# A change to a kernel

A Trainium2 kernel in raw Bass for eight cores. Each change is traced through the code before it is run; then its result is given, and at the end why.

## The inputs

From the reference program:

~~~python
D_MODEL = 1024
BATCH = 4
SEQ = 8192
DEPTH = 1
HEAD_DIM = 64
ATTN_HEADS = 8
KV_HEADS = 2
Q_PER_KV = ATTN_HEADS // KV_HEADS
WINDOW = 128
BLOCK = 128
ATTN_WIDTH = ATTN_HEADS * HEAD_DIM
KV_WIDTH = KV_HEADS * HEAD_DIM
POOL_WINDOWS = (2, 4, 8, 16)
POOL_GROUPS = len(POOL_WINDOWS)
POOL_WIDTH = D_MODEL - ATTN_WIDTH
POOL_GROUP_DIM = POOL_WIDTH // POOL_GROUPS
MIX_WIDTH = ATTN_WIDTH + POOL_WIDTH
IN_WIDTH = ATTN_WIDTH + 2 * KV_WIDTH + POOL_WIDTH
D_FF = ((8 * D_MODEL // 3 + 127) // 128) * 128
N_MOD = 9
ALPHA = (2.0 * DEPTH) ** 0.25
BETA = (8.0 * DEPTH) ** -0.25
LN_EPS = 1e-5
NEG_INF = -1e30
kernel_name = "hybrid_swa_sink_pool_macaron_deepnorm_adaln"
def setup_inputs(seed: int = 0) -> dict:
    key = jax.random.key(seed)
    ks = jax.random.split(key, 24)
    L, D, F = DEPTH, D_MODEL, D_FF
    nrm = lambda k, shape, s: jax.random.normal(k, shape, jnp.float32) * s
    col_scale = jnp.concatenate([
        jnp.ones((ATTN_WIDTH + KV_WIDTH,), jnp.float32),
        jnp.full((KV_WIDTH + POOL_WIDTH,), BETA, jnp.float32)])
    return {
        "x": nrm(ks[0], (BATCH, SEQ, D), 1.0),
        "c": nrm(ks[1], (BATCH, D), 1.0),
        "w_ada": nrm(ks[2], (L, D, N_MOD * D), 0.5 * D ** -0.5),
        "b_ada": nrm(ks[3], (L, N_MOD * D), 0.02),
        "ffn1_w_gate": nrm(ks[4], (L, D, F), D ** -0.5),
        "ffn1_w_up": nrm(ks[5], (L, D, F), BETA * D ** -0.5),
        "ffn1_w_down": nrm(ks[6], (L, F, D), BETA * F ** -0.5),
        "ln1_g": 1.0 + nrm(ks[7], (L, D), 0.02),
        "ln1_b": nrm(ks[8], (L, D), 0.02),
        "w_in": nrm(ks[9], (L, D, IN_WIDTH), D ** -0.5) * col_scale,
        "attn_sinks": nrm(ks[10], (L, ATTN_HEADS), 0.5),
        "pool_w_mix": nrm(ks[11], (L, POOL_GROUPS, POOL_GROUP_DIM, POOL_GROUP_DIM), POOL_GROUP_DIM ** -0.5),
        "pool_scale": 1.0 + nrm(ks[12], (L, POOL_WIDTH), 0.1),
        "w_out": nrm(ks[13], (L, MIX_WIDTH, D), BETA * MIX_WIDTH ** -0.5),
        "ln2_g": 1.0 + nrm(ks[14], (L, D), 0.02),
        "ln2_b": nrm(ks[15], (L, D), 0.02),
        "ffn2_w_gate": nrm(ks[16], (L, D, F), D ** -0.5),
        "ffn2_w_up": nrm(ks[17], (L, D, F), BETA * D ** -0.5),
        "ffn2_w_down": nrm(ks[18], (L, F, D), BETA * F ** -0.5),
        "ln3_g": 1.0 + nrm(ks[19], (L, D), 0.02),
        "ln3_b": nrm(ks[20], (L, D), 0.02),
    }
~~~

## The kernel

This version passes the check below. Parts that the changes do not touch are left out, as marked.

~~~python
import numpy as np
import ml_dtypes
from contextlib import ExitStack
import concourse.bass as bass
import concourse.mybir as mybir
from concourse.bass_utils import run_bass_kernel_spmd
F32 = mybir.dt.float32
BF16 = mybir.dt.bfloat16
U16 = mybir.dt.uint16
ALU = mybir.AluOpType
AF = mybir.ActivationFunctionType
AX = mybir.AxisListType
D = 1024
FF = 2816
NFC = 22
NGRP = 11
# ... lines 17 to 20 left out
ALPHA = 2.0 ** 0.25
LN_EPS = 1e-5
# ... lines 23 to 27 left out
    def __init__(self, name, lo=None, hi=None):
        self.name = name
        self.lo, self.hi = lo, hi
# ... lines 31 to 34 left out
class Op:
    __slots__ = ("eng", "fn", "reads", "writes", "dur", "dma", "nbytes", "waits", "lag", "soft")
    def __init__(self, eng, fn, reads=(), writes=(), dur=0.1, dma=None, nbytes=0, waits=(), lag=0.0):
        self.lag = lag
        self.soft = 0.0
        self.eng, self.fn, self.dur, self.dma, self.nbytes, self.waits = eng, fn, dur, dma, nbytes, waits
        self.reads, self.writes = reads, writes
class Prog:
# ... lines 43 to 53 left out
        self.bufs = []
    def new_sem(self, name):
        self.sems[name] = self.es.enter_context(self.nc.semaphore(name))
        self.dcnt[name] = 0
        return name
    def buf(self, name, lo=None, hi=None):
        b = Buf(name, lo, hi)
        if lo is not None:
            b.over = [o for o in self.bufs if o.lo < hi and lo < o.hi]
            for o in b.over:
                o.over = list(o.over) + [b]
            self.bufs.append(b)
        return b
    def needs(self, op):
        need = {}
        def add(ev):
            if ev is not None and need.get(ev[0], 0) < ev[1]:
                need[ev[0]] = ev[1]
# ... lines 72 to 98 left out
    def emit(self, op):
        t = self.start(op)
        eng = op.eng
# ... lines 102 to 104 left out
        for k, v in self.needs(op).items():
            if k == eng and eng == "pe":
                continue
            if self.waited[eng].get(k, 0) >= v:
                continue
            self.waited[eng][k] = v
            wl.append((k, v))
        if op.dma is not None:
            self.dcnt[op.dma] += 16
            ev = (op.dma, self.dcnt[op.dma])
            if eng == "pool":
                if len(self.sw) >= 16:
                    t = max(t, self.sw[-16])
                self.free_at[eng] = t + 0.9
            else:
# ... lines 120 to 126 stand in the diff
        else:
            self.cnt[eng] += 1
            ev = (eng, self.cnt[eng])
            self.free_at[eng] = t + op.dur
# ... lines 131 to 139 left out
    def flush(self, block):
        qs, sems = self.q, self.sems
        def mk(eng):
            def body(e):
                for wl, fn, ev in qs[eng]:
                    for k, v in wl:
                        e.wait_ge(sems[k], v)
                    ins = fn(e)
                    ins.then_inc(sems[ev[0]], 1 if ev[0] in ENG else 16)
# ... lines 149 to 154 left out
class Ring:
    gives = 0
    def __init__(self, items):
        self.free = list(items)
    def take(self):
        return self.free.pop(0) if self.free else None
    def give(self, x):
        self.free.append(x)
        Ring.gives += 1
class Sched:
    def __init__(self, P):
        self.P = P
        self.live = []
        self.flags = set()
        self.last = None
    def spawn(self, gen, prio):
        self.live.append([gen, None, prio])
        Ring.gives += 1
    def run(self):
        P = self.P
# ... lines 175 to 206 left out
                self.live.remove(s)
def build_program():
    nc = bass.Bass("TRN2", target_bir_lowering=False)
# ... lines 210 to 220 stand in the diff
    w_in = din("w_in_l", [8, 128, 1280])
    sinks_d = din("sinks_b", [128, 8])
    wmix_d = din("pool_w_mix", [4, 128, 128])
# ... lines 224 to 234 left out
    scr_wmo = nc.dram_tensor("scr_wmo", [128, 4, D], BF16).ap()
    scr_x1 = nc.dram_tensor("scr_x1", [TOK_IN, D], F32).ap()
    with ExitStack() as es:
        P = Prog(nc, es)
        S = Sched(P)
        flags = S.flags
        arena = es.enter_context(nc.sbuf_tensor("t_arena", [128, 207872 // 2], BF16))
        def view(lo, shape, dt=BF16):
# ... lines 243 to 245 left out
            nb = n * (4 if dt == F32 else 2)
# ... lines 247 to 254 left out
        class Tile:
            def __init__(self, name, lo, shape, dt=BF16):
                n = 1
                for s in shape:
                    n *= s
                self.ap = view(lo, shape, dt)
                self.buf = P.buf(name, lo, lo + n * (4 if dt == F32 else 2))
                self.name = name
                self.sem_name = None
                self.ring = None
            def sem(self):
                if self.sem_name is None:
                    self.sem_name = P.new_sem("d_" + self.name)
                return self.sem_name
        def sb(name, shape, dt=F32):
            return es.enter_context(nc.sbuf_tensor("t_" + name, list(shape), dt))
        G, W, A0, A1 = 0, 90112, 135168, 152064
        H0, H1, X0, N0, L0 = 168960, 175104, 181248, 193536, 199680
        ident = sb("ident_bf", [128, 128], BF16)
        masks = sb("masks", [128, 3, 128], BF16)
        negf = sb("negf", [128, 128])
        negsink = sb("negsink", [128, 8])
        sinkt = sb("sinkt", [128, 8])
# ... lines 278 to 295 stand in the diff
                self.f = ps[i]
                self.h = ps[i][:].bitcast(BF16)
                self.buf = P.buf(f"ps{i}")
                self.buf.one = True
        banks = [Bank(i) for i in range(8)]
        FB = Ring(banks[0:4])
        XB = Ring(banks[4:8])
        def take(ring):
            while True:
                x = ring.take()
                if x is not None:
                    return x
                yield None
        def until(*keys):
            while not all(k in flags for k in keys):
                yield None
# ... lines 312 to 314 left out
        XR = Ring(xs1)
        NR = Ring([Tile(f"n2b{i}", N0 + i * 2048, [1024]) for i in range(3)])
        def dmaq(eng, out, in_, tile_sem, reads=(), writes=(), nbytes=0, waits=()):
            return Op(eng, lambda e: e.dma_start(out=out, in_=in_), reads, writes, 0.1, tile_sem, nbytes, waits)
        def mm_n(n):
            return max(n / 2400.0, 0.065)
# ... lines 321 to 328 left out
        hTs = [HT("hT0", H0), HT("hT1", H1)]
        aTs = [AT("aT0", A0), AT("aT1", A1)]
        def ln_stats(src, B_src, eps):
            st, B_st = yield from take(st_ring)
# ... lines 333 to 339 left out
            yield Op("dve", lambda e: e.tensor_scalar(out=st[:, 15:16], in0=st[:, 12:13], scalar1=st[:, 14:15], scalar2=-1.0,
                                                      op0=ALU.mult, op1=ALU.mult), [B_st], [B_st], 0.21)
            return st, B_st
# ... lines 343 to 349 stand in the diff
            else:
                x = keep
            st, B_st = yield from ln_stats(x.ap, x.buf, LN_EPS)
            while not n2:
# ... lines 354 to 360 stand in the diff
            kc = kcs
            out, src = hT.ap[:, kc, 0:T], bk.h[:, j * 384:j * 384 + T]
            sc, bi = msc[:, 2 * mi + 1, kc:kc + 1], msc[:, 2 * mi, kc:kc + 1]
            rd = [bk.buf, B_msc[2 * mi], B_msc[2 * mi + 1]]
# ... lines 365 to 373 left out
        def transposes(n2s, hT, mi, tag, prio):
            T = len(n2s) * 128
            for r in range(4):
                bk = yield from take(XB)
                def tr(e, r=r, bk=bk):
                    for j in range(2):
                        for b, n2 in enumerate(n2s):
                            ins = e.transpose(out=bk.h[:, j * 384 + b * 128:j * 384 + (b + 1) * 128],
# ... lines 382 to 391 left out
        def load_block(dram, gb, rd=()):
            def mk(x):
                return dmaq("sp", x.ap, dram[gb * 128:(gb + 1) * 128, :], x.sem(), rd, [x.buf], 524288)
            return mk
        def take_n2(k, box):
# ... lines 397 to 401 left out
            Ring.gives += 1
            return n2s
        def pre_ffn1(t, hT, gate=()):
# ... lines 405 to 415 stand in the diff
            yield Op("act", lambda e: e.activation(out=sg[:, 0:T], in_=bg.f[:, 0:T], func=AF.Silu), [bg.buf], [B_sg], 0.19 + T / 1200)
            FB.give(bg)
            yield Op("dve", lambda e: e.tensor_tensor(out=aT.ap[:, fc, 0:T], in0=bu.f[:, 0:T], in1=sg[:, 0:T], op=ALU.mult),
# ... lines 419 to 422 left out
        def ffn_mm(bk, w, gu, s2, hT, T):
            def mm(e):
                for kc in range(8):
# ... lines 426 to 432 stand in the diff
                for q, (hT, aT) in enumerate(pairs):
                    bg = yield from take(FB)
                    yield ffn_mm(bg, w, 0, fc % 2, hT, 384)
                    bu = yield from take(FB)
                    yield ffn_mm(bu, w, 1, fc % 2, hT, 384)
                    S.spawn(silu_evac(fc, bg, bu, aT, 384, (tag, "aT", q, fc)), 0)
                if fc % 2 == 1:
                    flags.add((tag, "slot", fc // 2))
            flags.add((tag, "gu"))
        def ln_tail(x, lnt, eps, key, store=None):
            st, B_st = yield from ln_stats(x.ap, x.buf, eps)
            yield act_affine(x.ap, x.ap, st, [x.buf, B_st], [x.buf])
            st_ring.give((st, B_st))
# ... lines 446 to 461 left out
        def load_ln(lnt, i, gate=()):
            yield from until(*gate)
            for k, src in enumerate((lng_d[i], lnb_d[i])):
                yield dmaq("sp", lnt[k].ap, src.partition_broadcast(128), lnt[k].sem(), (), [lnt[k].buf], 524288)
        def add_evac(bk, x, h, key, ring=None):
# ... lines 467 to 470 left out
        def res_load(load, box, ring=None):
# ... lines 472 to 477 left out
        def down_first(aT):
            boxes = [[] for _ in range(3)]
            bks = []
# ... lines 481 to 483 left out
            for fc in range(NFC):
# ... lines 485 to 487 left out
                def mm(e, fc=fc):
                    for b in range(3):
                        for h in range(2):
                            ins = e.matmul(bks[2 * b + h][0].f[:], lhsT=aT.ap[:, fc, b * 128:(b + 1) * 128],
                                           rhs=wd1[fc].ap[:, h * 512:(h + 1) * 512], start=(fc == 0), stop=(fc == NFC - 1))
                    return ins
                yield Op("pe", mm, [aT.bufs[fc], wd1[fc].buf], [b[0].buf for b in bks], 6 * mm_n(512))
            for b in range(3):
# ... lines 496 to 499 left out
                def store(x, gb=b):
                    return dmaq("sp", scr_x1[gb * 128:(gb + 1) * 128, :], x.ap, x.sem(), [x.buf], [B_x1[gb]], 524288)
                S.spawn(after(ln_tail(boxes[b][0], ln1, EPS_POST, ("x1", b), store), ("ev1", 0, b, 0), ("ev1", 0, b, 1)), 1)
            flags.add(("S0", "down", 0))
        def down1(t, aT, tag):
            for b in range(3):
                gb = 3 * t + b
                box = []
                S.spawn(res_load(load_block(x_c, gb), box, XH if tag == "S9" and b == 1 else XR), 2)
                for h in range(2):
                    bk = yield from take(FB)
                    for part in range(2):
                        def mm(e, part=part, h=h, bk=bk, b=b):
                            for fc in range(part * 11, part * 11 + 11):
                                ins = e.matmul(bk.f[:], lhsT=aT.ap[:, fc, b * 128:(b + 1) * 128], rhs=wd1[fc].ap[:, h * 512:(h + 1) * 512],
                                               start=(fc == 0), stop=(fc == NFC - 1))
                            return ins
# ... lines 517 to 521 left out
                def store(x, gb=gb):
                    return dmaq("sp", scr_x1[gb * 128:(gb + 1) * 128, :], x.ap, x.sem(), [x.buf], [B_x1[gb]], 524288)
                S.spawn(after(ln_tail(box[0], ln1, EPS_POST, ("x1", gb), store), ("ev1", t, b, 0), ("ev1", t, b, 1)), 1)
# ... lines 525 to 633 stand in the diff
                if WST[k] < 0:
                    xs = x
                elif WST[k] in WST[:k]:
# ... lines 637 to 639 left out
            XR.give(xs)
            flags.add("wd1_all")
        def fold_one1(k, x):
# ... lines 643 to 659 stand in the diff
            yield dmaq("pool", wmixb.ap, wmix_d.rearrange("g c d -> c g d"), wmixb.sem(), (), [wmixb.buf], 262144)
            bk = yield from take(XB)
            def tr(e):
                for g in range(4):
                    ins = e.transpose(out=bk.h[:, g * 128:(g + 1) * 128], in_=wmixb.ap[:, g, :], identity=ident[:])
                return ins
            yield Op("pe", tr, [wmixb.buf, B_const], [bk.buf], 0.3)
            yield Op("act", lambda e: e.activation(out=wmixT.ap.rearrange("p g n -> p (g n)"), in_=bk.h[:, 0:512], func=AF.Copy),
                     [bk.buf], [wmixT.buf], 0.6)
            XB.give(bk)
# ... lines 670 to 712 stand in the diff
            flags.add(f"wd2_{ln}")
        d2_evs = {}
        lanes = [(P.buf(f"lane{i}"), P.new_sem(f"d_lane{i}")) for i in range(2)]
        def casts():
            yield from until(("S0", "down", 1))
            jobs = []
            for i in range(5):
                c = slice(i * 256, (i + 1) * 256)
                jobs.append((scr_win[:, :, c].rearrange("p k n -> k p n"), w_in[:, :, c], 1 << 20, None))
            for j in range(NGRP):
                jobs.append((scr_gu[j].rearrange("p k g n -> k p (g n)"), wgu_d[1][j], 1 << 21, j))
            t0 = max(P.free_at.values())
            for i, (dst, src, nb, j) in enumerate(jobs):
                op = dmaq("pool", dst, src, lanes[i % 2][1], (), [], nb)
                op.soft = t0
                t0 += nb / 90e3
                yield op
                cast_evs.setdefault(j, []).append(S.last)
            flags.add("casts")
        cast_evs = {}
        def p1_main():
# ... lines 734 to 739 left out
            for t in range(2, 9):
# ... lines 741 to 743 left out
                    S.spawn(pre_ffn1(t + 1, hTs[0]), 2)
                else:
                    S.spawn(pre_ffn1(9, hTs[0]), 2)
                    S.spawn(pre_ffn1(10, hTs[1], ("bg", ("t1", 9, "hT"))), 2)
                yield from until((("T", t), "aT", 0, 21))
                yield from down1(t, aTs[0], ("T", t))
            yield from until(("t1", 9, "hT"), ("t1", 10, "hT"), "bg")
            yield from gateup1([(hTs[0], aTs[0]), (hTs[1], aTs[1])], "S9")
            yield from until(("S9", "aT", 0, 21), ("S9", "aT", 1, 21))
            for t in (9, 10):
# ... lines 754 to 762 stand in the diff
                    bu = yield from take(FB)
                    yield ffn_mm(bu, w, 1, fc % 2, hT, 384)
# ... lines 765 to 775 stand in the diff
        S.spawn(bg_work(), 3)
        S.spawn(casts(), 3)
        win = Tile("win", G, [8, 1280])
# ... lines 779 to 803 left out
        def p2_setup():
            yield from until(("S9", "slot", 2), "bg", "casts")
            evw = cast_evs[None]
            yield dmaq("sp", win.ap, scr_win, win.sem(), (), [win.buf], 2621440, tuple(evw))
# ... lines 808 to 812 left out
            yield dmaq("sp", woa.ap, scr_woa, woa.sem(), [B_woa], [woa.buf], 1048576)
            yield dmaq("sp", wmo.ap, scr_wmo, wmo.sem(), [B_wmo], [wmo.buf], 1048576)
            yield dmaq("sp", amat.ap, amat_d, amat.sem(), (), [amat.buf], 524288)
# ... lines 816 to 823 left out
        def stream2():
            yield from until(("S9", "gu"), "casts", "bg")
            for t in range(NT2):
                for j in range(NGRP):
                    w = yield from take(WR)
                    yield dmaq("sp", w.ap, scr_gu[j].rearrange("p a b c -> p (a b c)"), w.sem(), (), [w.buf], 1048576,
# ... lines 830 to 832 left out
                for h in range(2):
                    for s in range(3):
                        n = 8 if s < 2 else 6
                        w = yield from take(WR)
                        yield dmaq("sp", w.ap[:, 0:n * 512], scr_d[h, s][:, 0:n, :].rearrange("p a b -> p (a b)"), w.sem(),
# ... lines 838 to 868 left out
                    def mm(e, c=c, bk=bk):
                        for kc in range(8):
                            ins = e.matmul(bk.f[:, 0:T], lhsT=win.ap[:, kc, c * 128:(c + 1) * 128], rhs=hTm.ap[:, kc, 0:T],
                                           start=(kc == 0), stop=(kc == 7))
                        return ins
# ... lines 874 to 907 left out
        def att_block(t, b, gb, par):
# ... lines 909 to 911 left out
            E = yield from take(Et)
# ... lines 913 to 918 left out
                def mm(e, half=half, bks=bks):
                    for ci in range(2):
                        for kv in range(2):
                            ins = e.matmul(bks[kv].f[:, ci * 256:(ci + 1) * 256], lhsT=qT.ap[kv * 64:(kv + 1) * 64, 2 * half + ci, b * 128:(b + 1) * 128],
                                           rhs=kT[par].ap[kv * 64:(kv + 1) * 64, b:b + 2, :].rearrange("p a n -> p (a n)"), start=True, stop=True)
                    return ins
# ... lines 925 to 1054 left out
        def c_main():
            yield from until("p2mem")
            S.spawn(c_pre(0, ()), 1)
            for t in range(NT2):
# ... lines 1059 to 1070 left out
                            def mm(e, bk=bk, gu=gu, s2=s2, wv=wv, T=T):
                                for kc in range(8):
                                    ins = e.matmul(bk.f[:, 0:T], lhsT=wv[:, kc, gu, s2 * 128:(s2 + 1) * 128], rhs=hTc.ap[:, kc, 0:T],
                                                   start=(kc == 0), stop=(kc == 7))
                                return ins
# ... lines 1076 to 1082 left out
                for h in range(2):
# ... lines 1084 to 1087 left out
                    for b, gb in enumerate(blocks):
                        bk = yield from take(FB)
                        for s in range(3):
                            n = 8 if s < 2 else 6
                            def mm(e, s=s, n=n, bk=bk, b=b, wv=wvs[s]):
                                for i in range(n):
                                    fc = s * 8 + i
                                    ins = e.matmul(bk.f[:], lhsT=aT2.ap[:, fc, b * 128:(b + 1) * 128], rhs=wv[:, i, :], start=(fc == 0),
                                                   stop=(fc == NFC - 1))
                                return ins
# ... lines 1098 to 1101 left out
                        if h == 1:
                            def store(x, gb=gb):
                                return dmaq("sp", out_c[(gb - 1) * 128:gb * 128, :], x.ap, x.sem(), [x.buf], [], 524288)
# ... lines 1105 to 1128 left out
def _consts():
    ident = np.eye(128, dtype=np.float32)
# ... lines 1131 to 1146 left out
            for tpp in range(max(t - w + 1, 0), t + 1):
                a_first[1, g, tpp, t] += 1.0 / cnt
            a_first[1, g, t, t] -= 1.0
    return ident, masks, neg, a_gen, a_first
# ... lines 1151 to 1156 stand in the diff
    f32 = lambda a: np.ascontiguousarray(np.asarray(a, dtype=np.float32))
    x = f32(x)
    c = f32(c)
    if "nc" not in _NC_CACHE:
        _NC_CACHE["nc"] = build_program()
    nc = _NC_CACHE["nc"]
    ident, masks, neg, a_gen, a_first = _consts()
    bf = ml_dtypes.bfloat16
    w_in_p = f32(w_in[0])
    w_in_p = np.concatenate([w_in_p[:, :512].reshape(D, 2, 4, 64).transpose(0, 2, 1, 3).reshape(D, 512), w_in_p[:, 512:]], axis=1)
    w_out_p = f32(w_out[0])
# ... lines 1168 to 1176 stand in the diff
        "ln2_g": f32(ln2_g[0]).reshape(1, -1), "ln2_b": f32(ln2_b[0]).reshape(1, -1),
        "ln3_g": f32(ln3_g[0]).reshape(1, -1), "ln3_b": f32(ln3_b[0]).reshape(1, -1),
        "w_in_l": np.ascontiguousarray(w_in_p).reshape(8, 128, 1280), "w_out_l": w_out_p,
        "sinks_b": np.ascontiguousarray(np.broadcast_to(f32(attn_sinks[0]).reshape(1, 8), (128, 8))),
# ... lines 1181 to 1185 left out
    for core in range(8):
        b, half = core // 2, core % 2
        own = x[b, half * TOK_OWN:(half + 1) * TOK_OWN]
# ... lines 1189 to 1195 stand in the diff
        m["amat"] = np.ascontiguousarray(am.transpose(1, 0, 2)).astype(bf)
        in_maps.append(m)
    if _NC_CACHE.get("maps_only"):
# ... lines 1199 to 1205 left out
~~~

## The check

Each version is built for the chip and then run in the instruction-level simulator with its race detector on. The run must end, and the outputs must be finite and agree with the reference within bounds. A version can fail by a data race, a semaphore race, a deadlock, NaN or inf, wrong values, a read of memory that it has not written, or a refusal by the build. The simulator fills memory that was never written with NaN and refuses most reads of bytes that still belong to an earlier tile. The race detector takes semaphore waits and drains, with what follows from them, as order. Queue order serves between TensorE's matmuls and transposes, except in the row-tile case below; on another engine it does not order a compute instruction's write after an earlier compute instruction's read, whatever the distance. It also counts as data races, when nothing orders them, two engines on one PSUM bank and 32-partition quadrant, reads included; two matmuls from different row tiles of one tiling mode into one bank and quadrant; and two Pool instructions in which different Q7 cores both read or both write the same 16 partitions, the cores being counted from each operand's start partition. A wait on an engine's compute instruction covers its earlier compute instructions. Most reads of SBUF or PSUM bytes last written under another tensor's name are refused, padding included.

## Change 1, to the kernel above

~~~diff
--- before.py
+++ after.py
@@ -120,7 +120,7 @@
                 self.free_at[eng] = t + 0.4
             t0 = max(self.dma_at[eng], t)
             busy = any(self.dma_at[o] > t0 for o in ENG if o != eng)
-            self.dma_at[eng] = t0 + op.nbytes / (150e3 if busy else 285e3)
+            self.dma_at[eng] = t0 + op.nbytes / (150e3 if busy else 285e3 if eng == "pool" else 340e3)
             self.fin[ev] = self.dma_at[eng] + 2.5
             if eng == "pool":
                 self.sw.append(self.fin[ev])
@@ -210,11 +210,10 @@
     def din(name, shape, dt=F32):
         return nc.dram_tensor(name, list(shape), dt, kind="ExternalInput").ap()
     x_c = din("x_c", [TOK_IN, D])
-    c_c = din("c_c", [128, 8])
-    w_ada = din("w_ada_l", [9, 8, 128, D])
-    b_ada_r = din("b_ada_r", [9, D])
+    c_row = din("c_row", [1, D])
+    w_adat = din("w_ada_t", [9, 8, 128, D])
     b_ada = din("b_ada_p", [128, 72])
-    wgu_d = [din("ffn1_w_gu", [NGRP, 8, 128, 512]), din("ffn2_w_gu", [NGRP, 8, 128, 512])]
+    wgu_d = [din("ffn1_w_gu", [NGRP, 4, 128, 1024]), din("ffn2_w_gu", [NGRP, 8, 128, 512])]
     wdn = [din("ffn1_w_down", [FF, D]), din("ffn2_w_down", [FF, D])]
     lng_d = [din("ln1_g", [1, D]), din("ln2_g", [1, D]), din("ln3_g", [1, D])]
     lnb_d = [din("ln1_b", [1, D]), din("ln2_b", [1, D]), din("ln3_b", [1, D])]
@@ -278,18 +277,18 @@
         msc = sb("msc", [128, 6, 8])
         biasp = sb("biasp", [128, 72])
         pscale = sb("pscale", [128, 4])
-        ct = sb("ct", [128, 8])
-        csb = sb("csb", [128, 8], BF16)
+        gcol = sb("gcol", [128, 8])
+        ghl = sb("ghl", [128, 2, 8], BF16)
         mhalf = sb("mhalf", [128, 4])
         NST = 8
         stt = sb("stt", [128, NST, 16])
         sgt = sb("sg", [128, 2, 384], BF16)
         att_s = sb("att_s", [128, 2, 4, 8])
         print("sbuf bytes remaining/partition:", nc.sbuf_bytes_remaining)
-        B_const, B_cs, B_mh = P.buf("const"), P.buf("cs"), P.buf("mhalf")
+        B_const, B_mh, B_gcol, B_ghl = P.buf("const"), P.buf("mhalf"), P.buf("gcol"), P.buf("ghl")
         B_msc = [P.buf(f"msc{i}") for i in range(6)]
         B_sink = P.buf("sink")
-        s_const, s_ct, B_ct = P.new_sem("d_const"), P.new_sem("d_ct"), P.buf("ct")
+        s_const = P.new_sem("d_const")
         ps = [es.enter_context(nc.psum_tensor(f"ps{i}", [128, 512], F32)) for i in range(8)]
         class Bank:
             def __init__(self, i):
@@ -343,7 +342,7 @@
         def act_affine(out, src, st, reads, writes, dur=1.24):
             return Op("act", lambda e: e.activation(out=out, in_=src, func=AF.Identity, scale=st[:, 14:15], bias=st[:, 15:16]),
                       reads, writes, dur)
-        def mod_block(load, n2, key, keep=None):
+        def mod_block(load, n2, key, keep=None, back=False):
             if keep is None:
                 x = yield from take(XR)
                 yield load(x)
@@ -354,7 +353,7 @@
                 yield None
             yield act_affine(n2[0].ap, x.ap, st, [x.buf, B_st], [n2[0].buf])
             st_ring.give((st, B_st))
-            if keep is None:
+            if keep is None or back:
                 XR.give(x)
             flags.add(key)
         def hT_evac(bk, kcs, T, hT, mi, key, j, r):
@@ -405,11 +404,15 @@
             yield from until("mh", *gate)
             box = [[] for _ in range(3)]
             for i in range(3):
-                S.spawn(mod_block(load_block(x_c, 3 * t + i), box[i], ("n1", t, i)), 2)
+                if t < 2:
+                    S.spawn(mod_block(None, box[i], ("n1", t, i), keep=x_first[3 * t + i], back=True), 2)
+                else:
+                    S.spawn(mod_block(load_block(x_c, 3 * t + i), box[i], ("n1", t, i)), 2)
             n2s = yield from take_n2(3, box)
             yield from until(*[("n1", t, i) for i in range(3)])
             yield from transposes(n2s, hT, 0, ("t1", t), 2)
         wgu = [Tile(f"wgu{j}", G + j * 8192, [8, 2, 256]) for j in range(NGRP)]
+        wguq = [[P.buf(f"wgu{j}_{q}", G + j * 8192 + q * 2048, G + (j + 1) * 8192 - (3 - q) * 2048) for q in range(4)] for j in range(NGRP)]
         wd1 = [Tile(f"wd{k}", W + k * 2048, [1024]) for k in range(NFC)]
         def silu_evac(fc, bg, bu, aT, T, key):
             sg, B_sg = yield from take(sg_ring)
@@ -426,7 +429,7 @@
                     ins = e.matmul(bk.f[:, 0:T], lhsT=w.ap[:, kc, gu, s2 * 128:(s2 + 1) * 128], rhs=hT.ap[:, kc, 0:T],
                                    start=(kc == 0), stop=(kc == 7))
                 return ins
-            return Op("pe", mm, [w.buf] + hT.bufs, [bk.buf], 8 * mm_n(T))
+            return Op("pe", mm, wguq[wgu.index(w)] + hT.bufs, [bk.buf], 8 * mm_n(T))
         def gateup1(pairs, tag):
             for fc in range(NFC):
                 w = wgu[fc // 2]
@@ -525,109 +528,116 @@
             flags.add((tag, "down", t))
         def load_small():
             yield Op("dve", lambda e: e.memset(mhalf[:], -0.5), [], [B_mh], 0.1)
+            yield Op("dve", lambda e: e.memset(msc[:], 0.0), [], B_msc, 0.1)
+            yield Op("dve", lambda e: e.memset(gcol[:], 0.0), [], [B_gcol], 0.1)
             flags.add("mh")
-            yield dmaq("act", ct[:], c_c, s_ct, (), [B_ct], 4096)
             lst = [(biasp[:], b_ada), (ident[:], ident_d), (masks[:], masks_d), (negf[:], negf_d), (sinkt[:], sinks_d),
                    (pscale[:], pscale_d)]
+            yield dmaq("act", csr0.ap, c_row.partition_broadcast(128), csr0.sem(), (), [csr0.buf], 524288)
             for i, (dst, src) in enumerate(lst):
                 yield dmaq("act", dst, src, s_const, (), [], 4096)
             B_const.last_w = (s_const, P.dcnt[s_const])
-            flags.add("small")
+            yield Op("act", lambda e: e.activation(out=csr0.ap, in_=csr0.ap, func=AF.Silu), [csr0.buf], [csr0.buf], 2.6)
+            flags.add("csr0")
             yield Op("dve", lambda e: e.tensor_scalar_mul(out=negsink[:], in0=sinkt[:], scalar1=-1.0), [B_const], [B_sink], 0.1)
-        def cs_gen():
-            yield from until("small")
-            yield Op("act", lambda e: e.activation(out=csb[:], in_=ct[:], func=AF.Silu), [B_ct], [B_cs], 1.5)
-            flags.add("cs")
-        ada0 = [Tile(f"ada0_{k}", A0 + k * 4096, [2, 1024]) for k in range(8)]
+        csr0 = Tile("csr0", L0 + 4096, [1024], F32)
+        ada0 = [Tile(f"ada0_{lo}_{k}", lo + k * 4096, [1024], F32) for lo in (A0, A1) for k in range(4)] + \
+               [Tile(f"ada0_{8 + k}", G + 16384 + k * 4096, [1024], F32) for k in range(8)]
+        x_first = []
+        def mod_dot(t, csr, out, B_out, lag=0.0):
+            return Op("dve", lambda e: e.scalar_tensor_tensor(out=t.ap, in0=t.ap, scalar=1.0, in1=csr.ap, op0=ALU.mult, op1=ALU.mult,
+                                                              accum_out=out), [t.buf, csr.buf, B_out], [t.buf, B_out], 1.28, lag=lag)
+        def mod_bias(sec, slot):
+            out, bi = msc[:, slot, :], biasp[:, sec * 8:sec * 8 + 8]
+            if slot % 2 == 0:
+                return Op("dve", lambda e: e.tensor_tensor(out=out, in0=out, in1=bi, op=ALU.add), [B_msc[slot], B_const], [B_msc[slot]], 0.17)
+            return Op("dve", lambda e: e.scalar_tensor_tensor(out=out, in0=out, scalar=1.0, in1=bi, op0=ALU.add, op1=ALU.add),
+                      [B_msc[slot], B_const], [B_msc[slot]], 0.17)
+        def ada_load(t, sec, j):
+            return dmaq("sp", t.ap, w_adat[sec][j], t.sem(), (), [t.buf], 524288)
+        def first_loads():
+            for i in range(3):
+                x = XR.take()
+                yield load_block(x_c, i)(x)
+                x_first.append(x)
+            flags.add("x0")
+            S.spawn(pre_ffn1(0, hTs[0]), 1)
+            S.spawn(ada_first(), 1)
+            for i in range(16):
+                yield ada_load(ada0[i], i // 8, i % 8)
+                if i in (8, 10, 12, 14):
+                    yield from gu_piece(0, (i - 8) // 2)
+                flags.add(("ada0", i))
+            for i in range(3):
+                x = yield from take(XR)
+                yield load_block(x_c, 3 + i)(x)
+                x_first.append(x)
+            S.spawn(pre_ffn1(1, hTs[1]), 2)
+            for j in range(1, NGRP):
+                for q in range(4):
+                    yield from gu_piece(j, q)
+                if j == 8:
+                    flags.add("gu1_some")
+            flags.add("gu1_all")
         def ada_first():
-            bk = yield from take(FB)
-            for i in range(8):
-                t = ada0[i]
-                yield dmaq("pool", t.ap, w_ada[i // 4][2 * (i % 4):2 * (i % 4) + 2].rearrange("k p n -> p k n"), t.sem(), (), [t.buf], 1048576)
-            flags.add("ada0_loads")
-            yield from until("cs")
-            for i in range(8):
-                def mm(e, i=i):
-                    for k in range(2):
-                        kc = 2 * (i % 4) + k
-                        for d in range(8):
-                            c = (i // 4) * 8 + d
-                            ins = e.matmul(bk.f[:, c:c + 1], lhsT=ada0[i].ap[:, k, d * 128:(d + 1) * 128], rhs=csb[:, kc:kc + 1],
-                                           start=(i == 0 and k == 0 and d == 0), stop=(i == 7 and k == 1 and d == 7), skip_group_check=True)
+            yield from until("csr0")
+            for i in range(16):
+                yield from until(("ada0", i))
+                yield mod_dot(ada0[i], csr0, msc[:, i // 8, i % 8:i % 8 + 1], B_msc[i // 8])
+                if i % 8 == 7:
+                    yield mod_bias(i // 8, i // 8)
+        gst = Ring([Tile(f"gst{k}", W + k * 4096, [1024], F32) for k in range(8)])
+        def gu_piece(j, q):
+            st = yield from take(gst)
+            yield dmaq("sp", st.ap, wgu_d[0][j, q], st.sem(), (), [st.buf], 524288)
+            S.spawn(gu_cast(st, j, q), 2)
+        def gu_cast(st, j, q):
+            out = wgu[j].ap[:, 2 * q:2 * q + 2].rearrange("p k g n -> p (k g n)")
+            if j > 0 and q % 2 == 1:
+                yield Op("dve", lambda e: e.tensor_copy(out=out, in_=st.ap), [st.buf], [wguq[j][q]], 0.75, lag=3.0)
+            else:
+                yield Op("act", lambda e: e.activation(out=out, in_=st.ap, func=AF.Copy), [st.buf], [wguq[j][q]], 1.24, lag=3.0 if j else 0.0)
+            gst.give(st)
+        def gate_row(sec, gate, gate_tile, scale):
+            yield Op("dve", lambda e: e.tensor_tensor(out=gcol[:], in0=gcol[:], in1=biasp[:, sec * 8:sec * 8 + 8], op=ALU.add),
+                     [B_gcol, B_const], [B_gcol], 0.17)
+            yield Op("dve", lambda e: e.tensor_copy(out=ghl[:, 0, :], in_=gcol[:]), [B_gcol], [B_ghl], 0.15)
+            yield Op("dve", lambda e: e.tensor_tensor(out=ghl[:, 1, :], in0=gcol[:], in1=ghl[:, 0, :], op=ALU.subtract), [B_gcol, B_ghl], [B_ghl], 0.17)
+            yield Op("dve", lambda e: e.memset(gcol[:], 0.0), [], [B_gcol], 0.1)
+            for h in range(2):
+                bk = yield from take(XB)
+                def mm(e, h=h, bk=bk):
+                    for j in range(4):
+                        for i in range(2):
+                            ins = e.matmul(bk.f[:, j * 128:(j + 1) * 128], lhsT=ghl[:, i, 4 * h + j:4 * h + j + 1].to_broadcast([128, 128]), rhs=ident[:],
+                                           start=(i == 0), stop=(i == 1))
                     return ins
-                yield Op("pe", mm, [ada0[i].buf, B_cs], [bk.buf], 16 * 0.04)
-            for k in range(2):
-                yield ada_out(bk, 8 * k, k, k)
-            FB.give(bk)
-            flags.add("ada0")
-        def ada_out(bk, col, sec, slot):
-            if slot % 2 == 0:
-                return Op("dve", lambda e: e.tensor_tensor(out=msc[:, slot, :], in0=bk.f[:, col:col + 8], in1=biasp[:, sec * 8:sec * 8 + 8],
-                                                           op=ALU.add), [bk.buf, B_const], [B_msc[slot]], 0.15)
-            return Op("dve", lambda e: e.scalar_tensor_tensor(out=msc[:, slot, :], in0=bk.f[:, col:col + 8], scalar=1.0,
-                                                              in1=biasp[:, sec * 8:sec * 8 + 8], op0=ALU.add, op1=ALU.add),
-                      [bk.buf, B_const], [B_msc[slot]], 0.15)
-        def ada_section(sec, stages, slot=None, gate=None, gate_tile=None, lag=15.0, loaded=False):
-            bks = []
-            for h in range(1 if gate is None else 2):
-                bks.append((yield from take(XB)))
-            bk = bks[0]
+                yield Op("pe", mm, [B_ghl, B_const], [bk.buf], 0.6)
+                yield Op("act", lambda e, h=h, bk=bk: e.activation(out=gate_tile.ap[:, h * 512:(h + 1) * 512], in_=bk.f[:], func=AF.Copy, scale=scale),
+                         [bk.buf], [gate_tile.buf], 0.6)
+                XB.give(bk)
+            flags.add(("gate", gate))
+        def ada_dots(sec, stages, csr, outs, B_out, lag, free=()):
             n = len(stages)
-            def ld(kc):
-                t = stages[kc % n]
-                return dmaq("pool", t.ap, w_ada[sec][kc], t.sem(), (), [t.buf], 524288)
-            for kc in range(0 if loaded else min(n, 8)):
-                yield ld(kc)
-            for kc in range(8):
-                t = stages[kc % n]
-                def mm(e, kc=kc, t=t):
-                    if gate is not None:
-                        for h in range(2):
-                            ins = e.matmul(bks[h].f[:], lhsT=csb[:, kc:kc + 1].to_broadcast([128, 128]), rhs=t.ap[:, h * 512:(h + 1) * 512],
-                                           start=(kc == 0), stop=(kc == 7))
-                        return ins
-                    for d in range(8):
-                        ins = e.matmul(bk.f[:, d:d + 1], lhsT=t.ap[:, d * 128:(d + 1) * 128], rhs=csb[:, kc:kc + 1],
-                                       start=(kc == 0 and d == 0), stop=(kc == 7 and d == 7), skip_group_check=True)
-                    return ins
-                yield Op("pe", mm, [t.buf, B_cs], [b.buf for b in bks], 8 * 0.04 if gate is None else 0.43, lag=lag)
-                if kc + n < 8:
-                    yield ld(kc + n)
-            if gate is None:
-                yield ada_out(bk, 0, sec, slot)
-                XB.give(bk)
-                flags.add(("msc", slot))
-            else:
-                yield dmaq("sp", gate_tile.ap, b_ada_r[sec:sec + 1, :].partition_broadcast(128), gate_tile.sem(), (), [gate_tile.buf], 524288)
-                for h in range(2):
-                    hs = slice(h * 512, (h + 1) * 512)
-                    yield Op("dve", lambda e, h=h, hs=hs: e.tensor_tensor(out=gate_tile.ap[:, hs], in0=bks[h].f[:], in1=gate_tile.ap[:, hs], op=ALU.add),
-                             [bks[h].buf, gate_tile.buf], [gate_tile.buf], 0.69)
-                    XB.give(bks[h])
-                flags.add(("gate", gate))
-        def fold_op(out, src, gt, scale, rd, wr, lag=10.0):
-            return Op("dve", lambda e: e.scalar_tensor_tensor(out=out, in0=src, scalar=scale, in1=gt.ap, op0=ALU.mult, op1=ALU.mult),
-                      rd, wr, 1.25, lag=lag)
-        g1stage = [Tile(f"g1s{k}", W + 22528 + k * 2048, [1024]) for k in range(8)]
+            for j in range(min(n, 8)):
+                yield ada_load(stages[j], sec, j)
+            for j in range(8):
+                yield mod_dot(stages[j % n], csr, outs[:, j:j + 1], B_out, lag)
+                if j + n < 8:
+                    yield ada_load(stages[j % n], sec, j + n)
+        def fold_op(out, src, gt, rd, wr, lag=10.0, eng="dve"):
+            return Op(eng, lambda e: e.tensor_tensor(out=out, in0=src, in1=gt.ap, op=ALU.mult), rd, wr, 1.25 if eng == "dve" else 2.4, lag=lag)
+        g1stage = [Tile(f"g1s{k}", W + 32768 + k * 4096, [1024], F32) for k in range(3)]
         gate1 = Tile("gate1", L0, [1024], F32)
         wst = [Tile(f"wst{i}", W + 24576 + i * 4096, [1024], F32) for i in range(5)] + [Tile("wst5", L0 + 4096, [1024], F32)]
         WST = (0, 1, 2, 3, 4, 0, 1, 2, 3, 4, 0, 1, 2, 1, 3, 2, 4, 3, 5, 4, -1, 5)
-        def gu_load(j):
-            return dmaq("pool", wgu[j].ap.rearrange("p k g n -> p k (g n)"), wgu_d[0][j].rearrange("k p n -> p k n"), wgu[j].sem(), (), [wgu[j].buf], 2097152)
-        def load_gu1():
-            yield from until("ada0_loads")
-            for j in range(NGRP):
-                if j == 7:
-                    flags.add("gu1_some")
-                    yield from until("g1loads")
-                yield gu_load(j)
         def fold_wd1():
-            yield from until("gu1_some", "cs")
-            for kc in range(8):
-                t = g1stage[kc]
-                yield dmaq("pool", t.ap, w_ada[2][kc], t.sem(), (), [t.buf], 524288)
-            flags.add("g1loads")
-            yield from ada_section(2, g1stage, gate=0, gate_tile=gate1, lag=3.0, loaded=True)
+            yield from until("gu1_some")
+            yield from ada_dots(2, g1stage, csr0, gcol, B_gcol, 2.0)
+            yield from gate_row(2, 0, gate1, 0.5 / ALPHA)
+            yield from until("gu1_all")
+            while len(gst.free) < 8:
+                yield None
             xs = None
             for k in range(NFC):
                 x = wst[WST[k]] if WST[k] >= 0 else (yield from take(XR))
@@ -643,17 +653,18 @@
             yield dmaq("sp", x.ap, wdn[0][k * 128:(k + 1) * 128, :], x.sem(), (), [x.buf], 524288)
             if k > 0:
                 yield from until(("wd1", k - 1))
-            yield fold_op(wd1[k].ap, x.ap, gate1, 0.5 / ALPHA, [x.buf, gate1.buf], [wd1[k].buf], 0.0)
+            yield fold_op(wd1[k].ap, x.ap, gate1, [x.buf, gate1.buf], [wd1[k].buf], 0.0, "pool" if k % 3 == 2 else "dve")
             flags.add(("wd1", k))
-        adas = [Tile(f"adas{k}", A1 + k * 2048, [1024]) for k in range(3)]
-        gateb = Tile("gateb", A1 + 6144, [1024], F32)
-        fst = Tile("fst", A1 + 10240, [1024], F32)
+        csr1 = Tile("csr1", A1, [1024])
+        adas = [Tile(f"adas{k}", A1 + 2048 + k * 4096, [1024], F32) for k in range(2)]
+        gateb = Tile("gateb", A1 + 10240, [1024], F32)
         fout = Tile("fout", A1 + 14336, [1024])
-        fst2 = Tile("fst2", A1, [1024], F32)
-        fout2 = Tile("fout2", H1 + 4096, [1024])
-        wmixb = Tile("wmixb", H1, [4, 128])
-        wmixT = Tile("wmixT", H1 + 1024, [4, 128])
-        wmoo = Tile("wmoo", H1 + 2048, [1024])
+        fst = Tile("fst", H1, [1024], F32)
+        wmixb = Tile("wmixb", H1 + 4096, [4, 128])
+        wmixT = Tile("wmixT", H1 + 5120, [4, 128])
+        dlane = [(Tile("dl0", A1, [1024], F32), Tile("do0", A1 + 4096, [1024])),
+                 (Tile("dl1", A1 + 6144, [1024], F32), fout),
+                 (fst, Tile("do2", H1 + 4096, [1024]))]
         B_woa, B_wmo, B_win = P.buf("scr_woa"), P.buf("scr_wmo"), P.buf("scr_win")
         B_d2, B_gu2 = P.buf("scr_d2"), [P.buf(f"scr_gu{j}") for j in range(NGRP)]
         def wmix_prep():
@@ -670,43 +681,51 @@
         def fold_wout():
             for c in range(4):
                 yield dmaq("sp", fst.ap, w_out[c], fst.sem(), (), [fst.buf], 524288)
-                yield fold_op(fout.ap, fst.ap, gateb, 1.0 / ALPHA, [fst.buf, gateb.buf], [fout.buf])
+                yield fold_op(fout.ap, fst.ap, gateb, [fst.buf, gateb.buf], [fout.buf], 6.0)
                 yield dmaq("sp", scr_woa[:, c, :], fout.ap, fout.sem(), [fout.buf], [], 262144)
                 B_woa.last_w = S.last
             for g in range(4):
                 yield dmaq("sp", fst.ap, w_out[4 + g], fst.sem(), (), [fst.buf], 524288)
-                yield Op("dve", lambda e, g=g: e.tensor_scalar(out=fst.ap, in0=fst.ap, scalar1=pscale[:, g:g + 1], scalar2=1.0 / ALPHA,
-                                                               op0=ALU.mult, op1=ALU.mult), [fst.buf, B_const], [fst.buf], 0.7, lag=10.0)
-                yield fold_op(fout.ap, fst.ap, gateb, 1.0, [fst.buf, gateb.buf], [fout.buf])
+                yield Op("dve", lambda e, g=g: e.tensor_scalar_mul(out=fst.ap, in0=fst.ap, scalar1=pscale[:, g:g + 1]), [fst.buf, B_const], [fst.buf], 0.75, lag=6.0)
+                yield fold_op(fout.ap, fst.ap, gateb, [fst.buf, gateb.buf], [fout.buf], 6.0)
+                bks = []
                 for h in range(2):
                     bk = yield from take(XB)
                     yield Op("pe", lambda e, g=g, h=h, bk=bk: e.matmul(bk.f[:], lhsT=wmixT.ap[:, g, :], rhs=fout.ap[:, h * 512:(h + 1) * 512],
                                                                        start=True, stop=True), [wmixT.buf, fout.buf], [bk.buf], 0.3, lag=4.0)
-                    yield Op("act", lambda e, h=h, bk=bk: e.activation(out=wmoo.ap[:, h * 512:(h + 1) * 512], in_=bk.f[:], func=AF.Copy),
-                             [bk.buf], [wmoo.buf], 0.6)
+                    bks.append(bk)
+                for h, bk in enumerate(bks):
+                    yield Op("act", lambda e, h=h, bk=bk: e.activation(out=fout.ap[:, h * 512:(h + 1) * 512], in_=bk.f[:], func=AF.Copy),
+                             [bk.buf], [fout.buf], 0.6)
                     XB.give(bk)
-                yield dmaq("sp", scr_wmo[:, g, :], wmoo.ap, wmoo.sem(), [wmoo.buf], [], 262144)
+                yield dmaq("sp", scr_wmo[:, g, :], fout.ap, fout.sem(), [fout.buf], [], 262144)
                 B_wmo.last_w = S.last
             flags.add("wout")
         def bg_work():
             yield from until(("S0", "down", 1))
+            yield dmaq("pool", csr1.ap, c_row.partition_broadcast(128), csr1.sem(), (), [csr1.buf], 524288)
             yield from wmix_prep()
-            yield from ada_section(5, adas, gate=1, gate_tile=gateb)
+            yield Op("act", lambda e: e.activation(out=csr1.ap, in_=csr1.ap, func=AF.Silu), [csr1.buf], [csr1.buf], 1.24, lag=5.0)
+            yield from ada_dots(5, adas, csr1, gcol, B_gcol, 6.0)
+            yield from gate_row(5, 1, gateb, 1.0 / ALPHA)
             S.spawn(fold_wout(), 3)
             for sec, slot in ((3, 2), (4, 3), (6, 4), (7, 5)):
-                yield from ada_section(sec, adas, slot=slot)
+                yield from ada_dots(sec, adas, csr1, msc[:, slot, :], B_msc[slot], 6.0)
+                yield mod_bias(sec, slot)
+                flags.add(("msc", slot))
+            yield from ada_dots(8, adas, csr1, gcol, B_gcol, 6.0)
             yield from until("wout")
-            yield from ada_section(8, adas, gate=2, gate_tile=gateb)
+            yield from gate_row(8, 2, gateb, 0.25 / ALPHA)
             flags.add("ada_done")
-            for ln in range(2):
+            for ln in range(3):
                 S.spawn(fold_wd2(ln), 3)
-            yield from until("wd2_0", "wd2_1")
+            yield from until("wd2_0", "wd2_1", "wd2_2")
             flags.add("bg")
         def fold_wd2(ln):
-            fs, fo = ((fst, fout), (fst2, fout2))[ln]
-            for k in range(ln, NFC, 2):
+            fs, fo = dlane[ln]
+            for k in range(ln, NFC, 3):
                 yield dmaq("sp", fs.ap, wdn[1][k * 128:(k + 1) * 128, :], fs.sem(), (), [fs.buf], 524288)
-                yield fold_op(fo.ap, fs.ap, gateb, 0.25 / ALPHA, [fs.buf, gateb.buf], [fo.buf], 12.0)
+                yield fold_op(fo.ap, fs.ap, gateb, [fs.buf, gateb.buf], [fo.buf], 6.0)
                 yield dmaq("sp", scr_d[:, k // 8, :, k % 8, :].rearrange("h p n -> p h n"), fo.ap.rearrange("p (h n) -> p h n", n=512),
                            fo.sem(), [fo.buf], [], 262144)
                 d2_evs[ln] = S.last
@@ -754,9 +773,12 @@
                 yield from down1(t, aTs[t - 9], "S9")
             flags.add("p1")
         def gateup1_gated(pairs, tag, _):
-            for fc in range(NFC):
-                w = wgu[fc // 2]
+            for step in range(NFC + 4):
                 for q, (hT, aT) in enumerate(pairs):
+                    fc = step - 4 * q
+                    if not 0 <= fc < NFC:
+                        continue
+                    w = wgu[fc // 2]
                     yield from until(("t1", q, "hT"))
                     bg = yield from take(FB)
                     yield ffn_mm(bg, w, 0, fc % 2, hT, 384)
@@ -765,11 +787,7 @@
                     S.spawn(silu_evac(fc, bg, bu, aT, 384, (tag, "aT", q, fc)), 0)
             flags.add((tag, "gu"))
         S.spawn(load_small(), 0)
-        S.spawn(cs_gen(), 0)
-        S.spawn(pre_ffn1(0, hTs[0]), 1)
-        S.spawn(pre_ffn1(1, hTs[1]), 2)
-        S.spawn(ada_first(), 1)
-        S.spawn(load_gu1(), 2)
+        S.spawn(first_loads(), 1)
         S.spawn(fold_wd1(), 3)
         S.spawn(load_ln(ln1, 0, ("wd1_all",)), 2)
         S.spawn(p1_main(), 4)
@@ -1151,6 +1169,9 @@
 def gu_layout(g, u):
     v = np.stack([g.reshape(8, 128, NGRP, 256), u.reshape(8, 128, NGRP, 256)], axis=3)
     return np.ascontiguousarray(v.transpose(2, 0, 1, 3, 4)).reshape(NGRP, 8, 128, 512)
+def gu_pieces(g, u):
+    v = gu_layout(g, u).reshape(NGRP, 4, 2, 128, 512)
+    return np.ascontiguousarray(v.transpose(0, 1, 3, 2, 4)).reshape(NGRP, 4, 128, 1024)
 def kernel(x, c, w_ada, b_ada, ffn1_w_gate, ffn1_w_up, ffn1_w_down, ln1_g, ln1_b,
            w_in, attn_sinks, pool_w_mix, pool_scale, w_out, ln2_g, ln2_b,
            ffn2_w_gate, ffn2_w_up, ffn2_w_down, ln3_g, ln3_b):
@@ -1168,9 +1189,9 @@
     w_out_p = np.concatenate([w_out_p[:512].reshape(2, 4, 64, D).transpose(1, 0, 2, 3).reshape(512, D), w_out_p[512:]], axis=0)
     w_out_p = np.ascontiguousarray(w_out_p).reshape(8, 128, D)
     shared = {
-        "w_ada_l": np.ascontiguousarray(f32(w_ada[0]).reshape(8, 128, 9, D).transpose(2, 0, 1, 3)), "b_ada_r": f32(b_ada[0]).reshape(9, D),
+        "w_ada_t": np.ascontiguousarray(f32(w_ada[0]).reshape(D, 9, 8, 128).transpose(1, 2, 3, 0)),
         "b_ada_p": np.ascontiguousarray(f32(b_ada[0]).reshape(72, 128).T),
-        "ffn1_w_gu": gu_layout(f32(ffn1_w_gate[0]), f32(ffn1_w_up[0])), "ffn2_w_gu": gu_layout(f32(ffn2_w_gate[0]), f32(ffn2_w_up[0])),
+        "ffn1_w_gu": gu_pieces(f32(ffn1_w_gate[0]), f32(ffn1_w_up[0])), "ffn2_w_gu": gu_layout(f32(ffn2_w_gate[0]), f32(ffn2_w_up[0])),
         "ffn1_w_down": f32(ffn1_w_down[0]),
         "ffn2_w_down": f32(ffn2_w_down[0]),
         "ln1_g": f32(ln1_g[0]).reshape(1, -1), "ln1_b": f32(ln1_b[0]).reshape(1, -1),
@@ -1189,7 +1210,7 @@
         halo = x[b, TOK_OWN - 128:TOK_OWN] if half == 1 else x[b, 0:128]
         m = dict(shared)
         m["x_c"] = np.ascontiguousarray(np.concatenate([halo, own], axis=0))
-        m["c_c"] = np.ascontiguousarray(c[b].reshape(8, 128).T)
+        m["c_row"] = np.ascontiguousarray(c[b].reshape(1, D))
         m["neg_first"] = neg if half == 0 else np.zeros((128, 128), np.float32)
         af = a_first if half == 0 else a_gen
         am = np.concatenate([af.reshape(8, 128, 128), a_gen.reshape(8, 128, 128)], axis=0)
~~~

### Trace

1. Hunks in order.
- emit: the DMA rate estimate; scheduling only.
- din: `c_row`, `w_ada_t` and an `ffn1_w_gu` of `[NGRP, 4, 128, 1024]`; `c_c`, `w_ada_l` and `b_ada_r` go.
- sb: `gcol`, `ghl` replace `ct`, `csb`.
- mod_block, pre_ffn1: x tiles of t = 0, 1 come from `x_first`; `back` returns them to XR.
- `wguq`: four bufs per wgu slot, read by ffn_mm.
- load_small, first_loads, ada_first: modulation moves from PE to DVE dots; msc and gcol are memset.
- gst, gu_piece, gu_cast: FFN1 weights arrive as fp32 and are cast by ACT or DVE.
- gate_row, ada_dots, fold_op: gates by identity matmuls; folds on DVE or Pool.
- csr1, adas, dlane, fold_wout, fold_wd2: restaged in A1 and H1.
- gateup1_gated: q = 1 runs four steps behind q = 0.
- spawns and host layouts.

2. SBUF space. The arena is 207872 bytes. The small tensors are 256+768+512+32+32+192+288+16+32+32+16+512+1536+256 = 4480, for a total of 212352. The Trainium skill gives 224 KiB active less 16 KiB of DMA scratch, which is about 208 KiB. That leaves a few hundred bytes, so it fits.

3. Layouts. `reshape(D, 9, 8, 128).transpose(1, 2, 3, 0)` gives [sec][j][p][d] = w_ada[d, sec*1024+j*128+p]. A dot over d with the broadcast row gives column j on partition p, which matches `biasp[:, sec*8+j]`. In gu_pieces, piece q holds kc = 2q and 2q+1 as [p][k][512]; the cast writes `wgu[j].ap[:, 2*q:2*q+2]`, 2*2*256*2 = 2048 bytes, and wguq spans lo to lo+2048. Both agree.

4. mod_dot is a DVE op with two SBUF inputs from partition 0 and a [128,1] fp32 accumulator output. Each column starts from a memset zero and is written once per section, so adding to it or replacing it gives the same sum. gcol is cleared again after ghl is formed. The Pool folds read and write SBUF only. gate_row's matmul has bf16 operands, M = 128, and 128 columns at j*128 of one bank; each start/stop pair finishes before the next j, so one group's clear cannot disturb a sum still open. The `ghl` hi/lo pair keeps the gate close to fp32. These are legal.

5. Address reuse. ada0[8..15] lie at G+16384 to G+49152, which is wgu2 to wgu5. Could a cast land before the dot? The sp queue issues 3 x loads, 16 ada loads, 4 gu0 pieces and 3 x loads before gu1. At 524288/340e3 = 1.54 us each, gu2 arrives near 49 us, while the last dot is near 35 us. The cast is emitted later and `over` links the two bufs. gst covers W to W+32768 and g1s W+32768 to W+45056. fold_wd1 waits for `len(gst.free) < 8` to end before it stages through `wst` in W. No clash appears.

6. x tiles. The first three `XR.take()` calls run before pre_ffn1(0) is spawned. Blocks 3 to 5 use the yielding take, fed by `if keep is None or back: XR.give(x)`. pre_ffn1(1) is spawned after all six are in `x_first`, so indices 3 to 5 exist.

7. Flags removed with their blocks: "small", "cs", "ada0_loads", "ada0", "g1loads". The printed consumers of "small", "cs", "ada0_loads" and "g1loads" are in removed code. "ada0" is different. The old ada_first ended with `flags.add("ada0")` after writing msc slots 0 and 1. In its place first_loads adds `("ada0", i)`, and that when a load is emitted. Membership is tested by `k in flags`, so a tuple does not satisfy the string. No printed line of the new program adds "ada0".

8. Does anything need that flag? hT_evac with mi = 0 reads `B_msc[0]` and `B_msc[1]`. Dependencies are collected in `emit` from ops already emitted, so an evacuation emitted before the modulation would get no wait on it. x arrives near 4 to 7 us and its transposes are ready near 10 us, while the old 8 MB of ada loads finish far later. The passing kernel must therefore hold the mi = 0 evacuation by some condition. pre_ffn1 waits only for "mh" and its n1 keys. The rest of hT_evac and of transposes is left out, so the exact condition is not visible. `("msc", 0)` was never added either, which leaves "ada0" as the only printed flag marking these slots complete.

9. The two readings. If the unprinted code waits for "ada0", `("t1", 0, "hT")` is never set, and the scheduler has live generators that can never advance. If it instead looks for a writer of B_msc, `memset(msc[:], 0.0)` with writes `B_msc` satisfies it near time 0; the evacuation then uses scale 0 and shift 0, and finite wrong values follow.

10. Cast ordering. ffn_mm now reads bufs written by gu_cast, and gateup1_gated waits only for hT. With hT0 near 35 us, two matmul groups of 1.28 us per fc put fc = 2 (wgu1) near 40 us. wgu1's pieces arrive from about 43 us and their casts carry `lag=3.0`. Formerly the DMA op itself wrote the buf and was emitted early. Could the matmul be emitted with no dependency on the cast? The choice rule of `run` and part of `needs` are left out, so this stays open as a second hazard (unwritten weights).

11. bg area. csr1 ends at A1+2048, adas at A1+10240, gateb at A1+14336, fout at A1+16384. dlane reuses A1 to A1+10240 after sec 8's dots; its third lane overlaps wmixb and wmixT only after "wout". gate_row(8) also follows "wout", so gateb is not rewritten under fold_wout. This closes.

12. Weighing. Layouts, space and address reuse hold. The earliest likely failure is the vanished "ada0" flag, met while the schedule is built, before any simulation. Zero modulation and uncast weights rank after it. The forecast is a deadlock found at build, with the uncertainty that the consuming line is not printed.

Verdict before the run: it deadlocks (chance of passing: 36 in 100).

### Result

The version failed with a semaphore race.

~~~text
SemaphoreRace: SP (I-26676) waits for semaphore $106 d_lane0 >= 112, which can be met by Pool (I-25417) (incremented it to 112) and also by Pool (I-25435) (incremented it to 128): on hardware the wait may pass after either.
~~~

## Trying a fix

SP's wait for 112 on `d_lane0` counts seven casts. `jobs` holds 16 entries, even ones on lane 0: i = 12 (`j` = 7) raises it to 112 and i = 14 (`j` = 9) to 128. The casts carry neither buffers nor waits, so nothing printed makes i = 14 wait for i = 12, and some of its increments may stand in for missing ones. The change likely exposed this by replacing `dmaq("pool", t.ap, w_ada[sec][kc], ...)` in `ada_section` with `ada_load` on SP: the old reloads made Pool wait for PE between casts. A repair must order each increment after those that earlier waits counted. A Pool wait for the lane's previous count covers every cast of both lanes, and needs no new semaphores and no return of the old loads.

~~~diff
--- before.py
+++ after.py
@@ -743,5 +743,6 @@
             t0 = max(P.free_at.values())
             for i, (dst, src, nb, j) in enumerate(jobs):
-                op = dmaq("pool", dst, src, lanes[i % 2][1], (), [], nb)
+                sem = lanes[i % 2][1]
+                op = dmaq("pool", dst, src, sem, (), [], nb, ((sem, P.dcnt[sem]),) if i > 1 else ())
                 op.soft = t0
                 t0 += nb / 90e3
~~~

Before i = 14 is issued, Pool waits for 112, so the increment to 128 follows everything SP counted; the same holds for each earlier pair on both lanes. The awaited cast is always emitted earlier, so no cycle arises, and no semaphore or SBUF byte is added. The schedule may shift. The main risk is a hidden second fault: left-out readers of `d2_evs` with its third lane, or values not yet compared. Chance of passing: 72 in 100.

The patched version passed the check.

The patched version passes, which confirms that ordering each lane's casts satisfies the detector; it was not run on a chip. It cures the fault. It gives up the overlap of a cast with the one two jobs earlier, also for jobs 2, 3 and 4, whose counts SP's `win` load takes together. The try says that a repair must order each increment after those that earlier waits counted; an order after the reader's wait would also serve. The pass does not prove that the old Pool loads gave the order; that was a guess, marked likely. No other printed place needs the same repair.

## Why change 1 failed

A count on a shared semaphore proves its DMAs complete only where each later increment is ordered after the wait or after the increments that the wait counted. The rule rests on the Trainium skill's DMA page: the engines finish independently, and a later DMA's early increments can fill an earlier count, with stale data measured. On a chip SP could thus load an unfinished part of `scr_gu[7]`.

Before the change, Pool's waits for matmuls that had themselves waited for an earlier Pool load likely separated the casts. Why this count was reported rather than a lower one is not settled.

The trace in hindsight. No step visited `casts`. Step 1 recorded "modulation moves from PE to DVE dots" but not that the loads changed from `dmaq("pool", ...)` to `dmaq("sp", ...)`, and step 7 followed removed flags rather than removed Pool waits. The printed `lanes[i % 2][1], (), [], nb`, sixteen jobs on two semaphores, would have shown partial-count waits with no printed order among the increments.

Steps 8 and 9 led to a forecast that rests on unprinted code waiting for the plain `"ada0"` flag; no printed line does. The patched version adds no such flag and passes, values included, so the deadlock did not occur; whether step 9's zero modulation did, within the bounds of the check, the printed lines do not settle. Step 10's uncast-weight hazard is answered by the pass: the patch leaves the `wguq` reads and `gu_cast` as they were, and the check reports neither NaN nor wrong values. The sum of step 2 recounts correctly. Step 5's 35 us for the last dot is too early: 23 loads of 1.54 us end near 35.5 us, and the 2.5 us that `emit` adds and the dot's 1.28 us put it near 39 us, still before gu2 arrives. Step 10's 35 us for hT0 is too early for the same reason if its evacuation waits for the result of that dot, which the printed lines do not show.

To carry over. Where several DMAs share one semaphore and a reader waits for a partial count, find for each later increment what orders it after that wait or after the increments that the wait counted. Look again when a change moves other DMAs, and the waits in front of them, off that queue.
